# A change to a kernel

A Trainium2 kernel in Tile. Each change is traced through the code before it is run; then its result is given, and at the end why.

## The inputs

From the reference program:

~~~python
D_MODEL = 1024
BATCH = 1
SEQ = 1024
DEPTH = 2
DEC_BATCH = 1
DEC_SEQ = 32
PAST_LEN = 1024
CHUNK = 64
Q_BLOCK = 128
N_META = 16
RMS_EPS = 1e-6
NEG_INF = -1e30
HEAD_DIM = 64
GDN_HEADS = D_MODEL // 128
GDN_DK = 128
GDN_DV = 128
GDN_QKV = GDN_HEADS * (2 * GDN_DK + GDN_DV)
CONV_W = 4
SSM_WIDTH = D_MODEL // 2
SSM_GROUP = 16
SSM_GROUPS = SSM_WIDTH // SSM_GROUP
SSM_STATE = 64
FOX_HEADS = D_MODEL // 128
DIFF_HEADS = D_MODEL // 256
DIFF_V = 2 * HEAD_DIM
ROT_DIM = HEAD_DIM // 4
ROPE_THETA = 500000.0
FFN_HIDDEN = ((8 * D_MODEL + 3 * 256 - 1) // (3 * 256)) * 256
EVEN_PROJ_SIZES = (GDN_QKV, GDN_HEADS * GDN_DV, GDN_HEADS, GDN_HEADS, SSM_WIDTH)
EVEN_PROJ = sum(EVEN_PROJ_SIZES)
EVEN_MIX = GDN_HEADS * GDN_DV + SSM_WIDTH
ODD_PROJ_SIZES = (FOX_HEADS * HEAD_DIM,) * 3 + (FOX_HEADS,) + (2 * DIFF_HEADS * HEAD_DIM,) * 2 + (DIFF_HEADS * DIFF_V,)
ODD_PROJ = sum(ODD_PROJ_SIZES)
ODD_MIX = FOX_HEADS * HEAD_DIM + DIFF_HEADS * DIFF_V
~~~

The reference program's inputs, by name, type and shape:

~~~text
x_prompt: float32 [1, 1024, 1024]
x_sample: float32 [1, 32, 1024]
state_conv: float32 [1, 1, 3, 3072]
state_delta: float32 [1, 1, 8, 128, 128]
state_ssm_re: float32 [1, 1, 32, 64]
state_ssm_im: float32 [1, 1, 32, 64]
cache_fox_k: float32 [1, 1, 1024, 8, 64]
cache_fox_v: float32 [1, 1, 1024, 8, 64]
cache_fox_logf: float32 [1, 1, 1024, 8]
cache_diff_k: float32 [1, 1, 1024, 8, 64]
cache_diff_v: float32 [1, 1, 1024, 4, 128]
meta_tokens: float32 [16, 1024]
norm_mix: float32 [2, 1024]
norm_ffn: float32 [2, 1024]
norm_final: float32 [1024]
w_in_even: float32 [1, 1024, 4624]
w_out_even: float32 [1, 1536, 1024]
conv_w: float32 [1, 4, 3072]
gdn_a_log: float32 [1, 8]
gdn_dt_bias: float32 [1, 8]
gdn_out_norm: float32 [1, 128]
ssm_lambda_re: float32 [1, 32, 64]
ssm_lambda_im: float32 [1, 32, 64]
ssm_log_dt: float32 [1, 32]
ssm_b_re: float32 [1, 32, 64, 16]
ssm_b_im: float32 [1, 32, 64, 16]
ssm_c_re: float32 [1, 32, 16, 64]
ssm_c_im: float32 [1, 32, 16, 64]
ssm_d: float32 [1, 512]
ssm_glu_w: float32 [1, 512, 512]
ssm_glu_b: float32 [1, 512]
w_in_odd: float32 [1, 1024, 3080]
w_out_odd: float32 [1, 1024, 1024]
fox_f_bias: float32 [1, 8]
diff_lambda: float32 [1, 4, 64]
diff_out_norm: float32 [1, 128]
ffn_w1: float32 [2, 1024, 2816]
ffn_w3: float32 [2, 1024, 2816]
ffn_w2: float32 [2, 2816, 1024]
~~~

## The kernel

This version passes the check below. Parts that the changes do not touch are left out, as marked.

~~~python
import math
from contextlib import ExitStack
import numpy as np
import concourse.bacc as bacc, concourse.tile as tile, concourse.bass as bass
from concourse import mybir
F32 = mybir.dt.float32
F32R = mybir.dt.float32r
BF = mybir.dt.bfloat16
AF = mybir.ActivationFunctionType
OP = mybir.AluOpType
PSUM = bass.MemoryType.PSUM
T = 1072
CH = [(0, 360), (360, 720), (720, 1072)]
D = 1024
HID = 2816
SQ = 448
class Cx:
    pass
def tpool(tc, name, bufs=1, space=None, side=None):
    kw = {} if space is None else {"space": space}
    if side:
        kw["side"] = side
    return tc.tile_pool(name=name, bufs=bufs, reuse_waits="tile", **kw)
def f(ap):
    return ap.bitcast(F32)
def split(cx, src, h, l, scale=None, eng=None):
    nc = cx.nc
    if scale is None:
        nc.scalar.activation(h, src, AF.Copy)
        (eng or nc.vector).tensor_sub(l, src, f(h))
    else:
        nc.scalar.activation(h, src, AF.Copy, scale=scale)
        nc.vector.scalar_tensor_tensor(l, src, scale, f(h), op0=OP.mult, op1=OP.subtract)
def load_w(cx, src, n, pool=None, nm="", bufs=2, eng=None, sub=None):
# ... lines 35 to 40 left out
    raw = pool.tile([128, m], F32, name=nm + "wraw", bufs=bufs)
    (eng or nc.sync).dma_start(raw[:, :n], src)
    h = pool.tile([128, m], F32R, name=nm + "wh", bufs=bufs)
    l = pool.tile([128, m], F32R, name=nm + "wl", bufs=bufs)
    split(cx, raw[:, :n], h[:, :n], l[:, :n], eng=sub)
    return h, l
def load_wt(cx):
    return [cx.wp.tile([128, 1024], dt, name=n, bufs=2) for n, dt in (("wraw", F32), ("wh", F32R), ("wl", F32R))]
def mm3(cx, ps, w, mov, kt, M, c0, c1, start=True, stop=True):
    nc = cx.nc
    wh, wl = w
    for k in range(kt):
        a = wh[:, k * M:(k + 1) * M]
        b = wl[:, k * M:(k + 1) * M]
        h, l = mov[k]
        nc.tensor.matmul(ps, a, h[:, c0:c1], start=start and k == 0, stop=False)
        nc.tensor.matmul(ps, a, l[:, c0:c1], start=False, stop=False)
        nc.tensor.matmul(ps, b, h[:, c0:c1], start=False, stop=stop and k == kt - 1)
def norm_r(cx, acc, r, c0, c1, n=D, ps=None):
    nc = cx.nc
    p = cx.ps.tile([128, 512], F32, name="pm", bufs=cx.npm) if ps is None else ps
    accs = acc if isinstance(acc, list) else [acc]
    cuts = [(i, c, min(c + 128, c1)) for i, c in enumerate(range(c0, c1, 128))]
    q = p[:, 508:512]
    for i, a, b in cuts:
# ... lines 66 to 71 left out
    for i, a, b in cuts:
        nc.tensor.matmul(p[:, a - c0:b - c0], s[:b - a, i:i + 1].to_broadcast([b - a, 128]), cx.ident[:b - a, :b - a], start=True, stop=True)
    nc.scalar.activation(r[:, c0:c1], p[:, :c1 - c0], AF.Copy)
def sq_acc(cx, x, acc, k, c0, c1, eng=None):
    nc = cx.nc
    if k == 0:
        nc.scalar.activation(acc[:, c0:c1], x[:, c0:c1], AF.Square)
        return
    s = cx.sqt()[:, :c1 - c0]
    nc.scalar.activation(s, x[:, c0:c1], AF.Square)
    (eng or nc.gpsimd).tensor_add(acc[:, c0:c1], acc[:, c0:c1], s)
def open_psum(cx, first=True):
    if first:
        cx.pses = ExitStack()
        cx.pd = cx.pses.enter_context(tpool(cx.tc, "epm", space=PSUM))
    cx.psF = ExitStack()
    cx.ps = cx.psF.enter_context(tpool(cx.tc, "fps", space=PSUM))
    n = [0]
    def pmt():
        n[0] += 1
        return cx.ps.tile([128, 512], F32, name="pm", bufs=6) if n[0] % 4 else pm2(cx)
    cx.pmt = pmt
def pm2(cx):
    return cx.pd.tile([128, 512], F32, name="pm", bufs=2)
HN = T // 2
HC = HN // 2
PAIRS = (1, 2, 3, 0)
UNITS = (
# ... lines 100 to 102 left out
    [("us", n, 1) for n in ("T2", "T3", "T4")] + [("us", "T2", 2)] +
    [("u7", "T1", 1), ("u7", "T1", 2), ("u8", "T1", 3), ("u8", "T1", 0)] + [("u8", "B22", i) for i in PAIRS] +
    [("mv", n, 2) for n in ("T3", "T4")] + [("mv", "B11", i) for i in PAIRS] +
    [("mv", n, i) for i in (3, 0) for n in ("T2", "T3", "T4")] + [("mv", "B21", i) for i in PAIRS],
)
def open_fa(cx):
    cx.fA = ExitStack()
    pa = cx.fA.enter_context(tpool(cx.tc, "fa"))
    cx.slot = lambda nm, bufs, dt=F32: pa.tile([128, T], dt, name=nm, bufs=bufs)
def open_fb(cx, layer, more):
    cx.fB = ExitStack()
    pb = cx.fB.enter_context(tpool(cx.tc, "fb"))
    mk = dict(more, mv=lambda: cx.slot("mv", 16, F32R), ot=lambda: cx.slot("ot", 3, F32R),
              us=lambda: pb.tile([128, T], F32R, name="us", bufs=4 if layer else 9))
    kinds = [u[0] for u in UNITS[layer] if u[0] != "mv"]
    n = [0]
    def us():
        n[0] += 1
        return mk[kinds[(n[0] - 1) % 12]]()
    cx.us, cx.sab = us, lambda: pb.tile([128, T], F32, name="sab", bufs=4)
    B = {n: {} for n in ("B11", "B21", "B22", "T1", "T2", "T3", "T4")}
# ... lines 124 to 127 left out
def new_mov(cx):
    return [(cx.slot("mv", 16, F32R), cx.slot("mv", 16, F32R)) for k in range(8)]
def prep(cx, mov, gain, c0, c1):
    for k in range(8):
        split(cx, cx.X[k][:, c0:c1], mov[k][0][:, c0:c1], mov[k][1][:, c0:c1], scale=gain[:, k:k + 1])
def s_parts(cx, src, dst, scale=None, eng=None):
    split(cx, src, dst[:, :HN], dst[:, HN:], scale=scale, eng=eng)
# ... lines 135 to 147 left out
def s_block(cx, B, gain, nm):
    n0, n1 = slice(0, HN), slice(HN, T)
    h, n = {"B11": (0, n0), "B21": (4, n0), "T1": (0, None), "B22": (4, n1)}[nm]
    for i in PAIRS:
        x, g = cx.X[i + h], gain[:, i + h:i + h + 1]
        if n is None:
            d = cx.sab()[:, n0]
            cx.nc.vector.tensor_sub(d, x[:, n1], x[:, n0])
            s_parts(cx, d, B[nm][i], scale=g)
        else:
            s_parts(cx, x[:, n], B[nm][i], scale=g)
def s_all(cx, B, gain):
    s_early(cx, B, gain, 1)
    s_early(cx, B, gain, 2)
    s_block(cx, B, gain, "B11")
    s_early(cx, B, gain, 3)
    s_early(cx, B, gain, 0)
    for nm in ("B21", "T1", "B22"):
        s_block(cx, B, gain, nm)
def two(ap):
    return ap.rearrange("p (b n) -> p b n", b=2)
def quad(cx, raws, B, first, eng):
# ... lines 170 to 181 left out
    def product(w, nm, to):
        cx.nop += 1
        op = cx.wp.tile([128, 1024], F32R, name=("wh", "wl")[cx.nop % 2], bufs=2)
        split(cx, w, op[:, :512], op[:, 512:])
        new = to not in bank
        if new:
            bank[to] = cx.ps.tile([128, 1024], F32, name="pq", bufs=3)
# ... lines 189 to 210 left out
FG = [(4, 'mv'), (4, 'mv'), (6, 'us'), (5, 'mv'), (3, 'us')]
def ffn(cx, w1, w3, w2, B, chunks, done, out=None):
# ... lines 213 to 215 left out
    ud = cx.dp.tile([22, 128, T], F32, name="ud%d" % cx.nud)
    xk = cx.dp.tile([8, 128, T], F32, name="xk%d" % cx.nud)
# ... lines 218 to 221 left out
    with tpool(cx.tc, "sps", space=PSUM) as cx.ps:
        for t in range(0, 22, 2):
            wa = [cx.wp.tile([128, 1024], F32, name="wraw", bufs=2) for e in range(2)]
# ... lines 225 to 229 left out
            def gate(o, p):
                if t == 0:
                    for c in CH:
                        norm_r(cx, cx.acc, r, *c, ps=pm2(cx))
                v.tensor_mul(two(o), p, two(r[:, :HN]))
# ... lines 235 to 237 left out
            for o in (o1, o2):
                nc.scalar.activation(o, o, AF.Silu)
                g.tensor_mul(o, o, r)
            u1, u2 = quad(cx, wb, B, lambda o, p: v.tensor_mul(two(o), p, two(o1[:, :HN])), g if t else v)
            v.tensor_mul(u1[:, HN:], u1[:, HN:], o1[:, HN:])
            v.tensor_mul(u2, u2, o2)
            for e, u in enumerate((u1, u2)):
                nc.sync.dma_start(ud[t + e], u)
    cx.ps = None
    open_psum(cx, False)
    X = cx.X = cx.new_x()
    ht = 0
    for gi, (n, where) in enumerate(FG):
# ... lines 251 to 262 left out
        def w2m(m):
            return w2[m][:, ht * 128:(ht + n) * 128]
# ... lines 265 to 271 left out
        else:
            w = []
            for m in range(0, 8, 2):
                raw, h, l = ([cx.wp.tile([128, 1024], F32, name="wraw", bufs=2), cx.us(), cx.us()] if m < 6 else load_wt(cx))
# ... lines 276 to 290 left out
def setup(cx, tc, ctx):
    cx.tc, cx.nc = tc, tc.nc
    nc = tc.nc
    cx.cp = ctx.enter_context(tc.tile_pool(name="const", bufs=1))
    cx.wp = ctx.enter_context(tc.tile_pool(name="w", bufs=2))
    pass
    cx.ones = cx.cp.tile([128, 128], F32, name="ones")
    nc.vector.memset(cx.ones, 1.0)
    cx.eps = cx.cp.tile([128, 1], F32, name="eps")
    nc.vector.memset(cx.eps, 1e-6)
def setup2(cx, tc, ctx, I):
    nc = tc.nc
    cx.npm, cx.ngp = 4, 4
    cx.dp = ctx.enter_context(tc.tile_pool(name="dr", bufs=1, space=bass.MemoryType.DRAM))
    cx.ident = cx.cp.tile([128, 128], F32, name="ident")
    nc.gpsimd.dma_start(cx.ident, I['ident'])
    cx.gain = cx.cp.tile([128, 5, 8], F32, name="gain")
    nc.sync.dma_start(cx.gain, I['gains'])
    cx.accp = ctx.enter_context(tc.tile_pool(name="accp", bufs=1))
    cx.acc = cx.accp.tile([128, T], F32, name="acc")
    cx.xd = cx.dp.tile([8, 128, T], F32, name="xd")
    def open_x(side="right"):
        cx.xs = ExitStack()
        xp = cx.xs.enter_context(tpool(tc, "xp", 8, side=side))
        cx.cslot = lambda: xp.tile([128, T], F32, name="xslot", bufs=6)
        cx.sqt = lambda: xp.tile([128, SQ], F32, name="sq", bufs=2)
        cx.xraw = lambda: xp.tile([128, T], F32, name="xraw", bufs=2)
        cx.new_x = lambda: [cx.xraw() if k in (1, 5) else cx.cslot() for k in range(8)]
    cx.open_x = open_x
    cx.nud = cx.nop = 0
TG = 1104
GAP = 32
C0 = [0] + [80 + 128 * c for c in range(8)]
def cmul(eng, o, a, b, t, neg_im=False, alt=None):
    ar, ai = a
    br, bi = b
    alt = alt or eng
    alt.tensor_mul(t[1], ai, bi)
    eng.tensor_mul(t[0], ar, br)
    alt.tensor_mul(t[2], ai, br)
    eng.tensor_mul(o[1], ar, bi)
    eng.tensor_sub(o[0], t[0], t[1])
    if neg_im:
        eng.scalar_tensor_tensor(o[1], o[1], -1.0, t[2], op0=OP.mult, op1=OP.subtract)
    else:
        eng.tensor_add(o[1], o[1], t[2])
def softplus(cx, out, y, e, u):
    nc = cx.nc
    nc.scalar.activation(e, y, AF.Abs)
    nc.scalar.activation(e, e, AF.Exp, scale=-1.0)
    nc.vector.tensor_scalar_add(u, e, 1.0)
    nc.scalar.activation(out, u, AF.Ln)
    nc.vector.tensor_scalar(u, u, -1.0, 1e-30, op0=OP.add, op1=OP.max)
    nc.vector.reciprocal(u, u)
    nc.vector.tensor_mul(e, e, u)
    nc.vector.scalar_tensor_tensor(out, out, 1e-30, e, op0=OP.max, op1=OP.mult)
    nc.vector.scalar_tensor_tensor(out, y, 0.0, out, op0=OP.max, op1=OP.add)
def bc(ap, n):
    return ap.to_broadcast(list(ap.shape[:-1]) + [n]) if ap.shape[-1] == 1 else ap.unsqueeze(len(ap.shape)).to_broadcast(list(ap.shape) + [n])
def sincos(cx, tl, th, n):
    nc = cx.nc
    outs = []
    MAGIC = 12582912.0
# ... lines 354 to 358 left out
    for sh in (0.0, math.pi / 2):
        k, r = tl(n), tl(n)
        nc.vector.tensor_scalar(k, th, 1 / (2 * math.pi), sh / (2 * math.pi), op0=OP.mult, op1=OP.add)
        nc.vector.tensor_scalar_add(k, k, MAGIC)
# ... lines 363 to 366 left out
        if sh:
            nc.vector.tensor_scalar_add(r, r, sh)
        nc.vector.tensor_scalar(r, r, lim, -lim, op0=OP.min, op1=OP.max)
        nc.scalar.activation(r, r, AF.Sin)
        outs.append(r)
    return outs
SB = {'M': 1, 'D': 4, 'Y': 4, 'ys': 2, 'wU': 2}
NP = 4
class S5:
    def __init__(self, cx, I, O):
        self.cx, self.I, self.O = cx, I, O
        self.usc = cx.dp.tile([512, 8, 135], F32, name="usc")
        self.hsc = cx.dp.tile([16, 16, 2, 240], F32, name="hsc")
        self.ysc = cx.dp.tile([32, 16, 8, 135], F32, name="ysc")
    def wide(self, nm):
        return self.p.tile([128, 270 * NP], F32, name=nm, bufs=SB.get(nm, 1))
    def slot(self, nm):
        return self.p.tile([128, (144 if nm == "ca" else 270 if nm == "ys" else 136) * NP], F32, name="s" + nm, bufs=SB.get(nm, 2))
    def temps(self):
        return [self.p.tile([128, 576], F32, name="st", bufs=6) for x in range(3)]
    def params(self):
# ... lines 388 to 390 left out
        used = [0]
        def tl(*s):
            n = math.prod(s)
            t = cx.acc[:, used[0]:used[0] + n]
            used[0] += n
            if len(s) == 2:
                return t.rearrange("p (a b) -> p a b", a=s[0])
            return t if len(s) == 1 else t.rearrange("p (a b c) -> p a b c", a=s[0], b=s[1])
        prm = tl(5, 16)
        nc.gpsimd.dma_start(prm, I['s5p'])
        self.prm = prm
        lr, dt, mag, th = (tl(16) for i in range(4))
        li = prm[:, 1]
        v.tensor_scalar_min(lr, prm[:, 0], -1e-4)
# ... lines 405 to 407 left out
        v.tensor_mul(th, li, dt)
        sn, cs = sincos(cx, tl, th, 16)
        t = [tl(16) for i in range(3)]
        pw = tl(2, 16, 9)
        v.memset(pw[:, 0, :, 0:1], 1.0)
        v.memset(pw[:, 1, :, 0:1], 0.0)
        ar, ai = pw[:, 0, :, 1], pw[:, 1, :, 1]
        v.tensor_mul(ar, mag, cs)
        v.tensor_mul(ai, mag, sn)
        tt = tl(3, 16, 4)
        n = 1
        while n < 8:
            a = [pw[:, x, :, 1:1 + n] for x in range(2)]
            b = [pw[:, x, :, n:n + 1].to_broadcast([128, 16, n]) for x in range(2)]
            o = [pw[:, x, :, n + 1:2 * n + 1] for x in range(2)]
            cmul(v, o, a, b, [tt[:, x, :, :n] for x in range(3)])
            n *= 2
        self.pw = pw
        u = tl(2, 16)
        v.tensor_copy(u[:, 0], cs)
        v.tensor_copy(u[:, 1], sn)
        w = tl(2, 16)
        m8 = tl(16)
        v.tensor_mul(m8, mag, mag)
        v.tensor_mul(m8, m8, m8)
        v.tensor_mul(m8, m8, m8)
        for a, b in ((u, w), (w, u), (u, w)):
            cmul(v, [b[:, 0], b[:, 1]], [a[:, 0], a[:, 1]], [a[:, 0], a[:, 1]], t)
        v.tensor_mul(t[0], w[:, 0], w[:, 0])
        v.tensor_mul(t[1], w[:, 1], w[:, 1])
# ... lines 438 to 440 left out
        v.tensor_mul(w[:, 1], w[:, 1], t[0])
        self.u8, self.m8 = w, m8
        den, cc = tl(16), tl(2, 16)
        nr = tl(16)
        v.tensor_mul(t[0], lr, lr)
        v.tensor_mul(t[1], li, li)
# ... lines 447 to 458 left out
    def matrices(self):
        nc, p, cc = self.cx.nc, self.p, self.cc
        v = nc.vector
        def tl(nm, *s):
            return p.tile([128] + list(s), F32, name=nm)
        mats = tl("s5mat", 4, 16, 16)
        nc.gpsimd.dma_start(mats, self.I['s5m'])
        bb = tl("s5bb", 2, 16, 16)
        tb = [x[:, :256].rearrange("p (a b) -> p a b", a=16) for x in self.temps()]
        cmul(v, [bb[:, 0], bb[:, 1]], [cc[:, x].unsqueeze(2).to_broadcast([128, 16, 16]) for x in range(2)],
             [mats[:, 0], mats[:, 1]], tb)
        self.bb, self.cm = bb, mats
        bd = tl("s5bd", 2, 16, 32)
        v.memset(bd, 0.0)
        for x in range(2):
# ... lines 474 to 476 left out
    def powers(self, nm, M, ps, nd, neg):
        v = self.cx.nc.vector
        o = [self.slot(nm), self.slot(nm)]
        n = 4 * nd * 16
        f4 = lambda x, b: x[:, b * n:(b + 1) * n].rearrange("p (a d m) -> p a d m", a=4, d=nd)
        for b in range(NP // 4):
            t = self.temps()
            pb = slice(ps.start + 4 * b, ps.start + 4 * b + 4)
            A = [self.pw[:, x, pb, 0:nd].unsqueeze(3).to_broadcast([128, 4, nd, 16]) for x in range(2)]
            B = [M[:, x, pb].unsqueeze(2).to_broadcast([128, 4, nd, 16]) for x in range(2)]
            cmul(v, [f4(x, b) for x in o], A, B, [f4(x, 0) for x in t], neg_im=neg, alt=self.cx.nc.gpsimd)
        return o
    def tables(self, hf):
        cx, I = self.cx, self.I
        nc = cx.nc
        v, g = nc.vector, nc.gpsimd
        ps = slice(NP * hf, NP * hf + NP)
        ep = self.powers("Y", self.bb, ps, 8, False)
        P = [self.slot("P"), self.slot("P")]
        t = self.temps()
        Pv = [x.rearrange("p (a j) -> p a j", a=NP) for x in P]
        tv = [x[:, :NP * 64].rearrange("p (a j) -> p a j", a=NP) for x in t]
        v.memset(Pv[0][:, :, 5:6], 1.0)
        v.memset(Pv[1][:, :, 5:6], 0.0)
        for x in range(2):
            v.tensor_copy(Pv[x][:, :, 6:7], self.u8[:, x, ps].unsqueeze(2))
        n = 1
        while n < 130:
            m = min(n, 130 - n)
            a = [Pv[x][:, :, 6:6 + m] for x in range(2)]
            b = [Pv[x][:, :, 5 + n:6 + n].to_broadcast([128, NP, m]) for x in range(2)]
            o = [Pv[x][:, :, 6 + n:6 + n + m] for x in range(2)]
            cmul(v, o, a, b, [x[:, :, :m] for x in tv], alt=g if m > 16 else None)
            n += m
        for x in range(2):
            v.tensor_copy(Pv[x][:, :, 0:5], Pv[x][:, :, 5:10])
        M8 = self.slot("M")
        mv = M8.rearrange("p (a j) -> p a j", a=NP)
        g.tensor_copy(mv, self.m8[:, ps].unsqueeze(2).to_broadcast([128, NP, 136]))
        g.memset(mv[:, :, 0:1], 0.0)
        g.memset(mv[:, :, 5:6], 0.0)
        return ep, Pv, M8
    def tables2(self, hf):
        cx = self.cx
        pkt = self.pkt
        nc = cx.nc
        v, g = nc.vector, nc.gpsimd
        ps = slice(NP * hf, NP * hf + NP)
        ca = self.powers("ca", self.cm[:, 2:4], ps, 9, True)
        cav = [x.rearrange("p (a q) -> p a q", a=NP) for x in ca]
        dl = self.p.tile([32, NP, 16], F32, name="s5dl")
        v.tensor_mul(dl, self.dsk[:, ps].unsqueeze(2).to_broadcast([32, NP, 16]),
                     self.e16.unsqueeze(1).to_broadcast([32, NP, 16]))
        for b in range(NP // 4):
            hz = self.slot("ys")
            hv = hz[:32, :960].rearrange("p (a q) -> p a q", q=240)
            q0 = NP * hf + 4 * b
            v.memset(hv[:, :, 0:112], 0.0)
            hp = pkt()
# ... lines 536 to 543 left out
        T = self.wide("wT")
        Tv = T[:, :256 * NP].rearrange("p (a q) -> p a q", q=128)
        for st in range(8):
            d = 16 * (7 - st)
            nc.sync.dma_start(Tv[d:d + 16], self.hsc[:, ps, :, 112 - 16 * st:240 - 16 * st].rearrange("m a e q -> m (a e) q"))
        return cav, T
    def main(self, hf, tabs, tabs2):
# ... lines 551 to 553 left out
        pkt = self.pkt
        ep, Pv, M8 = tabs
        ps = slice(NP * hf, NP * hf + NP)
        US = self.wide("wU")
        uv = US.rearrange("p (g j) -> p g j", j=135)
        us3 = self.usc.rearrange("(g m) s j -> s m g j", m=16)
        for st in range(8):
            d = 16 * (7 - st)
            nc.sync.dma_start(uv[d:d + 16], us3[st, :, 2 * NP * hf:2 * NP * (hf + 1), :])
        D = [self.slot("D"), self.slot("D")]
        Dv = [x.rearrange("p (a j) -> p a j", a=NP) for x in D]
        for x in range(2):
            v.tensor_copy(Dv[x][:, :, 0:1], self.prm[:, 3 + x, ps].unsqueeze(2))
        for b in range(NP // 4):
            E = []
            for x in range(2):
# ... lines 570 to 572 left out
                e = self.p.tile([128, 512], F32, name="s5E", bufs=2)
                nc.scalar.activation(e, pt, AF.Copy)
                E.append(e)
            for q0 in (4 * b, 4 * b + 2):
                n = 2
                pp = []
                for x in range(2):
# ... lines 580 to 586 left out
                    pp.append(pt[:, :n * 135].rearrange("p (a j) -> p a j", a=n))
                c, sn = [Pv[x][:, q0:q0 + n, 1:136] for x in range(2)]
                Av, Bv = [t[:, :n * 135].rearrange("p (a j) -> p a j", a=n) for t in self.temps()[:2]]
                o = [Dv[x][:, q0:q0 + n, 1:136] for x in range(2)]
                v.tensor_mul(o[0], pp[0], c)
# ... lines 592 to 596 left out
        Y = [self.slot("Y"), self.slot("Y")]
        for x in range(2):
            v.tensor_tensor_scan(Y[x], M8, D[x], 0.0, op0=OP.mult, op1=OP.add)
        X = D
        Pf = [x.rearrange("p a j -> p (a j)") for x in Pv]
        for b in range(NP // 4):
            sl = slice(544 * b, 544 * b + 544)
            cmul(v, [X[0][:, sl], X[1][:, sl]], [Y[0][:, sl], Y[1][:, sl]], [x[:, sl] for x in Pf], [t[:, :544] for t in self.temps()], alt=g)
        Xv = Dv
        for x in range(2):
            for n, col in ((0, 135), (1, 4)):
                g.tensor_copy(self.sst[:, x, n, ps].unsqueeze(2), Xv[x][:, :, col:col + 1])
        cav, T = tabs2
        yd = self.ysc.rearrange("g m t j -> t m g j")
        for b in range(NP // 4):
            YS = self.slot("ys")
# ... lines 613 to 620 left out
            yv = YS[:, :1080].rearrange("p (g j) -> p g j", j=135)
            g0 = 2 * NP * hf + 8 * b
            for t in range(8):
                nc.scalar.dma_start(yd[t, :, g0:g0 + 8, :], yv[16 * t:16 * t + 16])
    def glu(self, mixd, pool):
        cx, I = self.cx, self.I
        nc = cx.nc
        def s(nm, bufs, dt=F32):
            return pool.tile([128, 1080], dt, name=nm, bufs=bufs)
# ... lines 630 to 652 left out
def even_layer(cx, ctx, I, O):
    nc, tc = cx.nc, cx.tc
    v, g, sc = nc.vector, nc.gpsimd, nc.scalar
    mixd = cx.dp.tile([12, 128, T], F32, name="mixd")
    qkvd = cx.dp.tile([24, 128, TG], F32, name="qkvd")
    zd = cx.dp.tile([8, 128, T], F32, name="zd")
    qkd = cx.dp.tile([8, 128, 1152], F32, name="qkd")
    invd = cx.dp.tile([8, 128, 1152], F32, name="invd")
    GR = [(0, 3), (3, 6), (6, 8)]
    def c3(x):
        return x[:, :1152].rearrange("p (c i) -> p c i", c=9)
    BK = [(0, 4), (4, 8), (8, 9)]
    with ExitStack() as es:
# ... lines 666 to 671 left out
        def gpt():
            return pb.tile([128, 512], F32, name="gp", bufs=4)
        def pkt():
            return pb.tile([128, 512], F32, name="pk", bufs=2)
        def pkt5():
            turn[0] += 1
            i = turn[0] % 6
            return gpt() if i < 4 else pkt()
        first = [pkt, gpt, pkt, gpt]
        def pmt():
            return first.pop()() if first else pm2(cx)
        def const(nm, key, shape, eng=nc.gpsimd):
            t = pool.tile(shape, F32, name=nm)
            eng.dma_start(t, I[key])
            return t
# ... lines 687 to 691 left out
        cst = pool.tile([128, 24, 6], F32, name="cst")
        with ExitStack() as esA:
# ... lines 694 to 697 left out
            def s0t(nm, bufs):
                return s0.tile([128, TG], F32, name=nm, bufs=bufs)
# ... lines 700 to 703 left out
            s5.sst = pool.tile([128, 2, 2, 16], F32, name="s5st")
            mov = [(mp.tile([128, T], F32R, name="mv"), mp.tile([128, T], F32R, name="mv")) for k in range(8)]
            accs = [s0t("acc", 2) for i in range(2)]
            xin = [s0t("xin", 8) for k in range(8)]
            r = cv.tile([128, T], F32, name="er", bufs=1)
# ... lines 709 to 728 left out
            def dense(src, M, evict):
                w = src if isinstance(src, tuple) else load_w(cx, src, 8 * M, sub=wsub[0])
                for c0, c1 in CH:
                    full = pmt()
                    pt = full[:M, :c1 - c0]
                    mm3(cx, pt, w, mov, 8, M, c0, c1)
                    if c1 == T and late:
                        late.pop(0)(full[:, 400:409])
                    evict(pt, c0, c1)
            late = []
            wsub = [None]
            def s5_input():
                for m in range(4):
                    u = cv.tile([128, TG], F32, name="cy", bufs=cx.ncy)
                    uv = u[:, :1080].rearrange("p (s j) -> p s j", s=8)
                    g.memset(uv[:, :, 4:5], 0.0)
                    def ev(pt, c0, c1):
                        for a, b in ((c0, min(c1, 32)), (max(c0, 32), c1)):
                            if a >= b:
                                continue
                            j0, j1 = a // 8 + (a >= 32), b // 8 + (b > 32)
                            v.tensor_mul(uv[:, :, j0:j1], pt[:, a - c0:b - c0].rearrange("p (j s) -> p s j", s=8),
                                         r[:, a:b].rearrange("p (j s) -> p s j", s=8))
                    dense(I['wie'][m], 128, ev)
                    g.dma_start(s5.usc[m * 128:(m + 1) * 128].rearrange("c s j -> c (s j)"), u[:, :1080])
            gcd = cx.dp.tile([8, TG], F32, name="gcd")
            ba = s0t("ga", 4)
            g.memset(ba[:40], 0.0)
            def ev(pt, c0, c1):
                for a, b in ((c0, min(c1, 32)), (max(c0, 32), c1)):
                    if a < b:
                        o = GAP * (a >= 32)
                        v.tensor_mul(ba[:40, a + o:b + o], pt[:, a - c0:b - c0], r[:40, a:b])
# ... lines 762 to 766 left out
            ea = pool.tile([40, 1], F32, name="ea")
# ... lines 768 to 778 left out
            stats = pool.tile([128, 9, 40], F32, name="stats")
# ... lines 780 to 783 left out
            egt = pool.tile([128, 9, 8], F32, name="egt")
            sc.activation(egt, stats[:, :, 32:40], AF.Exp)
            sm_all = pool.tile([128, 8, 8, 9], F32, name="gsm")
            smalls = [(sm_all[:, :, h], pool.tile([128, 10], F32, name="egl", bufs=8)) for h in range(8)]
            def tok_tile(i, tile_i):
                pre = cv.tile([128, TG + 3], F32, name="pre", bufs=2)
                g.tensor_copy(pre[:, 0:3], cstate[:, i])
                g.memset(pre[:, 35:67], 0.0)
                def ev(pt, c0, c1):
                    for a, b in ((c0, min(c1, 32)), (max(c0, 32), c1)):
                        if a < b:
                            o = 3 + GAP * (a >= 32)
                            v.tensor_mul(pre[:, a + o:b + o], pt[:, a - c0:b - c0], r[:, a:b])
# ... lines 797 to 799 left out
                y = cv.tile([128, TG], F32, name="cy", bufs=cx.ncy)
# ... lines 801 to 808 left out
                    def norms(st):
                        for c in range(9):
                            nc.tensor.matmul(st[:, c:c + 1], pre[:, C0[c]:C0[c] + 128], cx.ones[:, 0:1], start=True, stop=True)
                        v.tensor_copy(sm[:, n], st)
                    late.append(norms)
                return y
            def qkv(n, h):
                sc.dma_start(qkvd[8 * n + h], tok_tile(8 * n + h, 4 + 4 * h + n))
            def zgate(h):
                z = cv.tile([128, TG], F32, name="cy", bufs=cx.ncy)
                def ev(pt, c0, c1):
                    v.tensor_mul(z[:, c0:c1], pt, r[:, c0:c1])
                dense(I['wie'][4 + 4 * h + 3], 128, ev)
                sc.activation(z[:, :T], z[:, :T], AF.Silu)
                sc.dma_start(zd[h], z[:, :T])
            def pre_head(h, nd):
                k, q, gcr = s1t("kq", 3), s1t("kq", 3), s1t("gcr", 2)
                nc.sync.dma_start(k[:, :TG], qkvd[8 + h])
                nc.sync.dma_start(q[:, :TG], qkvd[h])
                nc.sync.dma_start(gcr[:, :TG], gcd[h:h + 1].to_broadcast([128, TG]))
                sm, egl = smalls[h]
                nk, nq, rk, rq = sm[:, 0], sm[:, 1], sm[:, 2], sm[:, 3]
# ... lines 831 to 837 left out
                DT = s1t("N", 4)
                Dv = c3(DT)
                for c in range(9):
                    v.scalar_tensor_tensor(Dv[:, c], gcr[:, C0[c]:C0[c] + 128], gct[:, c:c + 1], mneg[:, int(c > 0)],
                                           op0=OP.subtract, op1=OP.min)
                sc.activation(kds, kds, AF.Exp)
                sc.activation(DT, DT, AF.Exp)
# ... lines 845 to 851 left out
                for c in range(0, 9, 2):
                    p = pkt()
                    for d in range(c, min(c + 2, 9)):
                        ks = k[:, C0[d]:C0[d] + 128]
                        o = (d - c) * 256
                        nc.tensor.matmul(p[:, o:o + 128], ks, ks, start=True, stop=True)
                        nc.tensor.matmul(p[:, o + 128:o + 256], ks, q[:, C0[d]:C0[d] + 128], start=True, stop=True)
                    for d in range(c, min(c + 2, 9)):
                        o = (d - c) * 256
                        v.scalar_tensor_tensor(qv[:, d], p[:, o + 128:o + 256], rk[:, d:d + 1], Dv[:, d], op0=OP.mult, op1=OP.mult)
# ... lines 862 to 870 left out
            def substitute(nd, xd, n):
                NB, XB = (st1.tile([128, 1024], F32, name=nm, bufs=1)[:n] for nm in ("NB", "XB"))
                TB = st1.tile([128, 256], F32, name="TB", bufs=2)
# ... lines 874 to 878 left out
                for j in range(31):
                    m = 31 - j
                    t = TB[:n, :m * (j + 1)].rearrange("p (i a) -> p i a", i=m)
                    g.tensor_mul(t, nbv[:, j, j + 1:32].unsqueeze(2).to_broadcast([n, m, j + 1]),
                                 xbv[:, j:j + 1, 0:j + 1].to_broadcast([n, m, j + 1]))
                    g.tensor_sub(xbv[:, j + 1:32, 0:j + 1], xbv[:, j + 1:32, 0:j + 1], t)
                nc.sync.dma_start(xd.rearrange("h c b i a -> (h c b) (i a)"), XB)
            def inverse(h, Nv, xd):
                X = c3(s1t("iv", 4))
# ... lines 888 to 890 left out
                ZT = s1t("iv", 4)
# ... lines 892 to 895 left out
                for c in R4:
# ... lines 897 to 900 left out
                    ms[c] = st1.tile([128, 512], F32, name="ms", bufs=3)
                    sc.activation(ms[c], p, AF.Copy)
                for c in R4:
                    p = gpt()
                    for d in range(2):
                        M, MT = ms[c][:, d * 256:d * 256 + 128], ms[c][:, d * 256 + 128:d * 256 + 256]
                        nc.tensor.matmul(p[:, d * 128:d * 128 + 128], MT, M, start=True, stop=True)
                        nc.tensor.matmul(p[:, 256 + d * 128:256 + d * 128 + 128], M, Zv[:, c + d], start=True, stop=True)
                    m2[c] = st1.tile([128, 256], F32, name="m2", bufs=3)
# ... lines 910 to 920 left out
            def group(n):
                a, b = GR[n]
                while late:
                    late.pop(0)(pkt()[:, :9])
                for i in range(2):
                    sc.activation(sm_all[:, i, a:b], sm_all[:, i, a:b], AF.Sqrt, bias=cx.eps)
                    v.reciprocal(sm_all[:, 2 + i, a:b], sm_all[:, i, a:b])
                nd = cx.dp.tile([b - a, 9, 4, 32, 32], F32, name="ndr%d" % n)
                xd = cx.dp.tile([b - a, 9, 4, 32, 32], F32, name="xdr%d" % n)
                return nd, xd, [pre_head(h, nd[h - a]) for h in range(a, b)]
            def group2(n, st):
                nd, xd, N = st
                a, b = GR[n]
                substitute(nd, xd, 36 * (b - a))
            def group3(n, st):
                nd, xd, N = st
                a, b = GR[n]
                for h in range(a, b):
                    inverse(h, N[h - a], xd[h - a])
# ... lines 940 to 942 left out
            def s1t(nm, bufs):
                return st1.tile([128, 1152], F32, name=nm, bufs=bufs)
            G = {}
# ... lines 946 to 956 left out
            with ExitStack() as es5:
                s5.p = es5.enter_context(tpool(tc, "s5"))
                s5.pkt = pkt5
                s5.matrices()
                for hf in range(16 // NP):
                    s5.main(hf, s5.tables(hf), s5.tables2(hf))
                g.dma_start(O['ssm'], s5.sst)
# ... lines 964 to 971 left out
        ps = es.enter_context(tpool(tc, "bps", space=PSUM))
        def rct(p):
            return ps.tile([128, 512], F32, name="rc" + p, bufs=2)
        s5.pmt = lambda: pm2(cx)
        with ExitStack() as esG:
            s5.glu(mixd, esG.enter_context(tpool(tc, "glu", side="right")))
# ... lines 978 to 980 left out
        def gpt():
            return ps.tile([128, 512], F32, name="bg", bufs=2)
        def bslot(nm, bufs):
            return bp.tile([128, 1152], F32, name=nm, bufs=bufs)
        def recur(h):
            sm, egl = smalls[h]
            nk, nq, rk, rq, Pm, kds = (sm[:, i] for i in (0, 1, 2, 3, 4, 6))
            P = "ab"[h % 2]
# ... lines 989 to 998 left out
            for a, b in BK:
# ... lines 1000 to 1003 left out
                for c in range(a, b):
                    sc.activation(c3(ke)[:, c], pv[:, c - a], AF.Copy, scale=egt[:, c, h:h + 1])
                v.tensor_mul(c3(kd)[:, a:b], pv, kds[:, a:b].unsqueeze(2).to_broadcast([128, b - a, 128]))
                p = gpt()
                for c in range(a, b):
# ... lines 1009 to 1018 left out
            q0 = bp.tile([128, 128], F32, name="q0" + P)
# ... lines 1020 to 1023 left out
            ss = bp.tile([128, 9], F32, name="oss" + P)
            S = None
            Ss = bp.tile([128, 128], F32, name="Ss", bufs=2)
            nc.sync.dma_start(Ss, I['sdelta'][h])
            for c in range(9):
# ... lines 1029 to 1035 left out
                vn = bp.tile([128, 128], F32, name="vn" + P, bufs=2)
                v.tensor_scalar_mul(vn, p, Pm[:, c:c + 1])
                p2 = bank[:, 128:256]
                Sn = bp.tile([128, 128], F32, name="S" + P, bufs=3)
                if c == 0:
# ... lines 1041 to 1045 left out
                    Sn = bp.tile([128, 128], F32, name="S" + P, bufs=3)
# ... lines 1047 to 1057 left out
                jk = bp.tile([128, 128], F32, name="jk" + P)
                sc.activation(jk, ov[:, c], AF.Square, accum_out=ss[:, c:c + 1])
                S = Sn
# ... lines 1061 to 1080 left out
            z = xp.tile([128, T], F32, name="zr")
# ... lines 1082 to 1089 left out
        def load_mix(k, tiles):
            raw, h, l = tiles()
            nc.sync.dma_start(raw, mixd[k])
            split(cx, raw, h, l)
            return h, l
        def rtiles():
            return [xp.tile([128, T], d, name="r" + n, bufs=b) for n, d, b in (("raw", F32, 1), ("h", F32R, 4), ("l", F32R, 4))]
        def ltiles():
            return cx.slot("ot", 3), cx.slot("mv", 16, F32R), cx.slot("mv", 16, F32R)
# ... lines 1099 to 1112 left out
        for m in range(5):
            out_part([m], [(mvs, 0)], lambda: cx.pd.tile([128, 512], F32, name="pm", bufs=2), False)
# ... lines 1115 to 1122 left out
LP = 1040
NPD = 6
ORD = [1, 5, 2, 6, 3, 7, 0, 4]
LAM_INIT = 0.8 - 0.6 * math.exp(-0.3)
def cumsum(cx, tp, x, rows, nb, bs, out):
# ... lines 1128 to 1130 left out
    one = tp.tile([8, 1056], F32, name="cs1", bufs=1)
# ... lines 1132 to 1134 left out
    tot = tp.tile([8, 64], F32, name="cs2", bufs=1)
    off = tp.tile([8, 64], F32, name="cs3", bufs=1)
# ... lines 1137 to 1142 left out
def odd_layer(cx, mov, I, O):
# ... lines 1144 to 1146 left out
    qs = {n: dp.tile([8, 64, T], F32, name="dr" + n) for n in ("qf", "kf", "qd", "kd")}
    vs = {n: dp.tile([4, 128, T], F32, name="dr" + n) for n in ("vf", "vd")}
    cA = {n: dp.tile([128, T], F32, name="drA" + n) for n in ("qd", "kd")}
    cB = {n: dp.tile([128, T], F32, name="drB" + n) for n in ("qd", "kd")}
    bp = dp.tile([8, LP], F32, name="drbp")
    bsm = dp.tile([8, 1056], F32, name="drbs")
    mixd = dp.tile([8, 128, T], F32, name="mixo")
# ... lines 1154 to 1158 left out
    with cx.fA:
        r = cx.acc
        cx.xs.close()
        def dense(src, M, out, scale=None, norm=False):
            w = load_w(cx, src, 8 * M)
            for c0, c1 in CH:
                pt = cx.pmt()[:M, :c1 - c0]
                mm3(cx, pt, w, mov, 8, M, c0, c1)
                if norm:
                    norm_r(cx, cx.acc, r, c0, c1, ps=cx.pmt())
                if scale is None:
                    v.tensor_mul(out[:, c0:c1], pt, r[:M, c0:c1])
                else:
                    v.scalar_tensor_tensor(out[:, c0:c1], pt, scale, r[:M, c0:c1], op0=OP.mult, op1=OP.mult)
        def out_t():
            return cx.slot("ot", 3)
# ... lines 1175 to 1196 left out
        def rope(nm):
            A = cx.slot("r", 1)
            nc.sync.dma_start(A, cA[nm])
            B = out_t()
            nc.sync.dma_start(B, cB[nm])
            C = out_t()
            nc.sync.dma_start(C, I['rope'][0])
            v.tensor_mul(A, A, C)
            S = out_t()
# ... lines 1206 to 1212 left out
        with ExitStack() as es1:
# ... lines 1214 to 1216 left out
            fb = tp.tile([8, 1], F32, name="fb")
            g.dma_start(fb, I['ffb'])
            f, a, b, c = (tp.tile([8, 1080], F32, name="f%d" % i) for i in range(4))
            dense(I['wf'], 8, f[:, :T], norm=True)
            cx.pmt = lambda: cx.ps.tile([128, 512], F32, name="pm", bufs=6)
# ... lines 1222 to 1234 left out
            def finish(t, src):
                m = tp.tile([128, 32], F32, name="smx", bufs=2)
                v.tensor_copy(m, src)
                g.dma_start(mixd[t][:, 0:32], m)
# ... lines 1239 to 1246 left out
        cx.ps = esP.enter_context(tpool(tc, "aps", space=PSUM))
# ... lines 1248 to 1250 left out
        def pmt():
            turn.append(0)
            if len(turn) % 2 or cx.ntr2:
                return cx.ps.tile([128, 512], F32, name="pm", bufs=1)
            return cx.pS.tile([128, 512], F32, name="pm2", bufs=1)
        cx.pmt = pmt
        at = Attention(cx, esF.enter_context(tpool(tc, "at", side="right")), I, qs, vs, bp, bsm, mixd)
        wd = at.wd = dp.tile([4, 18, 128], F32, name="drw")
# ... lines 1259 to 1267 left out
    xd2 = dp.tile([8, 128, T], F32, name="xd2")
# ... lines 1269 to 1271 left out
    m7p, m7 = m7, [m7.tile([128, T], F32R, name="u7", bufs=2) for e in range(2)]
    def out_w(m, k0, k1):
        return load_w(cx, I['woo'][m][:, 128 * k0:128 * k1], 128 * (k1 - k0))
    with ExitStack() as es:
        hi = es.enter_context(tpool(tc, "at3", side="right"))
        cx.pS = es.enter_context(tpool(tc, "apsd", space=PSUM, side="right"))
        def parts(k, slots):
            raw = hi.tile([128, T], F32, name="oraw", bufs=2)
            nc.sync.dma_start(raw, mixd[k])
            if k < 4:
                w = hi.tile([128, T], F32, name="oraw", bufs=2)[:, :LP]
                for e in range(2):
                    src = wd[k].rearrange("(e i) p -> e (i p)", e=2)[e:e + 1, :LP]
                    nc.sync.dma_start(w[64 * e:64 * e + 64], src.to_broadcast([64, LP]))
                g.tensor_mul(raw[:, 32:], raw[:, 32:], w)
            h, l = (slots(n) for n in "hl")
            split(cx, raw, h, l)
            return h, l
        def beside():
            mix = [parts(k, lambda n: hi.tile([128, T], F32R, name="mx" + n, bufs=4)) for k in range(4)]
            yield
            for m in ORD:
                x = hi.tile([128, T], F32, name="oraw", bufs=2)
# ... lines 1295 to 1309 left out
        more = {n: (lambda p=p, n=n, b=b: p.tile([128, T], F32R, name=n, bufs=b)) for p, n, b in ((m7p, "u7", 2), (m8, "u8", 6))}
# ... lines 1311 to 1324 left out
    B = open_fb(cx, 1, more)
    s_all(cx, B, cx.gain[:, 3])
    return esM, B
QF = [(128 * i, 128) for i in range(8)] + [(1024, 16)]
QD = [(0, 16)] + [(16 + 128 * i, 128) for i in range(8)]
# ... lines 1330 to 1344 left out
LO = ("identb", "lo", "mkb", "dg", "dl", "lam", "opair", "araw", "aQ", "aKh", "aKl", "V", "mixt", "mxd", "smd", "zero")
class Attention:
    def __init__(self, cx, pool, I, qs, vs, bp, bsm, mixd, hi=None):
        self.hi = hi or pool
        self.cx, self.pool, self.I, self.qs, self.vs, self.bp, self.bsm, self.mixd = cx, pool, I, qs, vs, bp, bsm, mixd
        self.ev = 0
        self.nmix = 2
    def masks(self):
        nc = self.cx.nc
        self.identb = self.t([128, 128], "identb", 1, BF)
        nc.vector.tensor_copy(self.identb, self.cx.ident)
        mkf = self.t([128, 384 if self.QT is QF else 256], "lo", 1)[:, :256].rearrange("p (a q) -> p a q", a=2)
        nc.gpsimd.dma_start(mkf, self.I['amask'])
        self.mkb = self.t([128, 2, 128], "mkb", 1, BF)
        nc.vector.tensor_copy(self.mkb, mkf)
    def t(self, shape, nm, bufs, dt=F32):
        return (self.pool if nm in LO else self.hi).tile(shape, dt, name=nm, bufs=bufs)
    def trt(self):
        self.tn = getattr(self, "tn", 0) + 1
        if self.cx.ntr2 and self.tn % (2 + self.cx.ntr2) >= 2:
            return self.cx.pS.tile([128, 512], F32, name="trS", bufs=self.cx.ntr2)
        return self.cx.ps.tile([128, 512], F32, name="tr", bufs=2)
    def pot(self):
        return self.cx.ps.tile([128, 512], F32, name="po", bufs=1)
    def load_v(self, nm):
        nc = self.cx.nc
        V = self.t([128, 9, 512], "V", 1)
        nc.gpsimd.memset(V[:, 8], 0.0)
        for t in range(4):
            raw = self.t([128, T], "mixt", self.nmix)
            nc.sync.dma_start(raw, self.vs[nm][t])
            put_v(self.cx, V, raw, t, self.trt)
        return V
    def load_map(self, qd, kd, m, bufs):
        nc = self.cx.nc
        q = self.t([128, T], "araw", 1)[:, :LP]
        Q, Kh, Kl = (self.t([128, LP], n, bufs, F32R) for n in ("aQ", "aKh", "aKl"))
        for e in range(2):
            nc.sync.dma_start(q[64 * e:64 * e + 64], qd[m][:, 32:T])
            nc.sync.dma_start(f(Kl[64 * e:64 * e + 64]), kd[m][:, 32:T])
        nc.scalar.activation(Q, q, AF.Copy)
        nc.gpsimd.tensor_sub(Q[64:128], q[64:128], f(Q[64:128]))
        nc.scalar.activation(Kh, f(Kl), AF.Copy)
        nc.gpsimd.tensor_sub(Kl, f(Kl), f(Kh))
        return Q, Kh, Kl
    def score(self, pt, mp, i, mask, k0, n):
        nc = self.cx.nc
        Q, Kh, Kl = mp
        q0, nq = self.QT[i]
        lhs = Q[:, q0:q0 + nq]
        a, b = max(q0, k0), k0 + n
        nc.tensor.matmul(pt, lhs, Kh[:, k0:k0 + n], start=True, stop=False)
        if a < b:
            nc.tensor.matmul(pt[:, a - k0:b - k0], self.identb[:nq, :nq], self.mkb[:nq, mask, a - q0:b - q0], start=False, stop=False)
        nc.tensor.matmul(pt, lhs, Kl[:, k0:k0 + n], start=False, stop=True)
    def transposed(self, P, nq, L, p_of, tag, bufs):
# ... lines 1401 to 1403 left out
        for a in range(0, nk, 4):
# ... lines 1405 to 1408 left out
            PT = self.t([128, 4, 128], tag, bufs)
# ... lines 1410 to 1417 left out
    def ptile(self, bufs):
        return self.t([128, LP if self.QT is QF else 1152], "P", bufs)
    def pad(self, P, nq, L):
        Lr = (L + 127) // 128 * 128
        if Lr > L:
            self.cx.nc.gpsimd.memset(P[:nq, L:Lr], 0.0)
# ... lines 1424 to 1442 left out
    def sample(self, kind, gi, finish, pst):
# ... lines 1444 to 1448 left out
        for e in range(2):
            pr = 2 * gi + e
            K = self.t([128, 1056], "sK", 2)
            nc.sync.dma_start(K[:, :1024], I['ckT'][kind, pr])
            nc.sync.dma_start(K[:, 1024:1056], qs[kn][2 * pr:2 * pr + 2].rearrange("h d t -> (h d) t")[:, 0:32])
            Q = self.t([128, 64], "sQ", 2)
# ... lines 1455 to 1466 left out
        P = self.t([128, 1152], "sP", 1) if kind == 0 else self.ptile(NPD)
        sm = self.t([128, 6], "sms", 2)
        nm, sums, w = sm[:, 0:1], sm[:, 3:4], sm[:, 4:5]
        for n, (k0, k1) in enumerate(((0, 512), (512, 1024), (1024, 1056))):
            S = pst()[:, :k1 - k0]
# ... lines 1472 to 1492 left out
        PT = self.transposed(P, 128, 1056, pst, "sPT" if kind == 0 else "PT", 3 if kind == 0 else 4)
# ... lines 1494 to 1519 left out
    def fox_v(self, t):
# ... lines 1521 to 1524 left out
        V = self.t([128, 9, 2, 128], "VS", 2, F32R)
# ... lines 1526 to 1533 left out
    def fox(self, nS):
# ... lines 1535 to 1539 left out
        for hp in range(4):
            for e in range(2):
# ... lines 1542 to 1545 left out
                if e == 0:
                    V = self.fox_v(hp)
# ... lines 1548 to 1550 left out
                for i0 in range(0, 9, 3):
                    P = []
# ... lines 1553 to 1582 left out
    def exp_rows(self, mp, i, mask, bias, nm, sums, nP, nS):
        nc = self.cx.nc
        q0, nq = self.QT[i]
        L = q0 + nq
        P = self.ptile(nP)
        for k0 in range(0, L, 512):
            n = min(512, L - k0)
            S = self.cx.pS.tile([128, 512], F32, name="S", bufs=nS)[:nq, :n]
# ... lines 1591 to 1595 left out
    def diff(self, last, nS, beside):
# ... lines 1597 to 1615 left out
        V = None
        od = self.t([128, 4, 32], "od", 1)
        for h in range(4):
            if h > 1:
                self.sample(1, h - 2, lambda t, src: v.tensor_copy(od[:, t], src),
                            lambda: cx.ps.tile([128, 512], F32, name="pm", bufs=cx.npm))
# ... lines 1622 to 1625 left out
            if V is None:
                V = self.load_v("vd")
# ... lines 1628 to 1630 left out
            for i in range(9):
# ... lines 1632 to 1634 left out
                L = q0 + nq
# ... lines 1636 to 1645 left out
                PT = self.transposed(P1, nq, L, self.trt, "PT", 4)
# ... lines 1647 to 1668 left out
    def sample_out(self, od, dg, last):
# ... lines 1670 to 1675 left out
        p = cx.ps.tile([128, 512], F32, name="pm", bufs=cx.npm)[:, :128]
# ... lines 1677 to 1684 left out
def tiles(W):
    K, N = W.shape
    return np.ascontiguousarray(W.reshape(K // 128, 128, N // 128, 128).transpose(2, 1, 0, 3).reshape(N // 128, 128, K))
def cols(W):
    K, M = W.shape
    return np.ascontiguousarray(W.reshape(K // 128, 128, M).transpose(1, 0, 2).reshape(128, -1))
def pairs(a):
    s = a.shape[2:]
    a = a.reshape(16, 2, 64, *s)
    return np.moveaxis(a, 0, 2).reshape(128, 16, *s)
def pack(i):
    A = np.ascontiguousarray
# ... lines 1697 to 1699 left out
    W = i['w_in_even'][0]
# ... lines 1701 to 1726 left out
    a['e16'] = np.tile(np.eye(16, dtype=np.float32), (2, 1))
# ... lines 1728 to 1741 left out
def pack_odd(i, a):
    A = np.ascontiguousarray
    W = i['w_in_odd'][0]
# ... lines 1745 to 1753 left out
    a['rope'] = np.stack([np.tile(np.concatenate([c, c]), (8, 1)), np.tile(np.concatenate([-s, s]), (8, 1))]).astype(np.float32)
# ... lines 1755 to 1763 left out
CHF = [(0, 448), (448, 816), (816, T)]
OUTS = {
# ... lines 1766 to 1768 left out
def program(tc, I, O):
    with ExitStack() as ctx:
# ... lines 1771 to 1776 left out
        B = open_fb(cx, 0, {})
        s_all(cx, B, cx.gain[:, 2])
        mov = []
        def to_odd(c0, c1):
            if not mov:
                mov.extend(new_mov(cx))
            prep(cx, mov, cx.gain[:, 1], c0, c1)
# ... lines 1784 to 1786 left out
        def final(c0, c1):
            if not r:
                r.append(cx.slot("mv", 16))
            norm_r(cx, cx.acc, r[0], c0, c1, ps=cx.pmt())
            for k in range(8):
                x, g, rc = cx.X[k][:, c0:c1], cx.gain[:, 4, k:k + 1], r[0][:, c0:c1]
                if 0 < c0 and (k >= 5 or c1 < T):
                    nc.scalar.activation(x, x, AF.Copy, scale=g)
                    nc.gpsimd.tensor_mul(x, x, rc)
                else:
                    nc.vector.scalar_tensor_tensor(x, x, g, rc, op0=OP.mult, op1=OP.mult)
                (nc.sync, nc.scalar)[k % 2].dma_start(O['y'][k][:, c0:c1], x)
# ... lines 1799 to 1801 left out
def kernel(**inputs):
    from concourse.bass_utils import run_bass_kernel_spmd
    inputs = {k: np.asarray(v) for k, v in inputs.items()}
    arrays = pack_odd(inputs, pack(inputs))
    nc = bacc.Bacc("TRN2", target_bir_lowering=False, num_devices=1)
    I = {n: nc.dram_tensor(f"in_{n}_dram", a.shape, mybir.dt.from_np(a.dtype), kind="ExternalInput").ap()
         for n, a in arrays.items()}
    O = {n: nc.dram_tensor(f"out_{n}_dram", s, F32, kind="ExternalOutput").ap() for n, s in OUTS.items()}
    with tile.TileContext(nc, schedule_with_timeline_sim=True) as tc:
        program(tc, I, O)
    res = run_bass_kernel_spmd(nc, [{f"in_{n}_dram": a for n, a in arrays.items()}], core_ids=[0]).results[0]
    return unpack({n: np.asarray(res[f"out_{n}_dram"]) for n in OUTS})
def unpack(o):
    A = np.ascontiguousarray
    y = o['y'].reshape(1024, T).T
    cv = o['conv'].transpose(2, 1, 0).reshape(6, 3072)
    s = o['ssm'].reshape(2, 64, 2, 2, 16).transpose(2, 3, 4, 0, 1).reshape(2, 2, 1, 1, 32, 64)
    out = [A(y[48:])[None], A(y[:32])[None], A(cv[:3])[None, None], A(cv[3:])[None, None],
           A(o['delta'][0])[None, None], A(o['delta'][1])[None, None],
           A(s[0, 0]), A(s[0, 1]), A(s[1, 0]), A(s[1, 1])]
    for n, sh in (('foxk', (8, 64)), ('foxv', (8, 64)), ('logf', (8,)), ('diffk', (8, 64)), ('diffv', (4, 128))):
        t = A(o[n].reshape(-1, T).T)
        out += [t[32:].reshape(1, 1, 1040, *sh), t[:32].reshape(1, 1, 32, *sh)]
    return tuple(out)
~~~

## The check

Each version is built for the chip and then run in the instruction-level simulator with its race detector on. The run must end, and the outputs must be finite and agree with the reference within bounds. A version can fail by a data race, a semaphore race, a deadlock, NaN or inf, wrong values, a read of memory that it has not written, or a refusal by the build. The simulator fills memory that was never written with NaN and refuses most reads of bytes that still belong to an earlier tile. Tile gives a tile its slot at its first write; tiles of one tag take their slots in the order in which the code first writes them, while other ready work may be reordered; a deadlock over slots is found when the kernel is built. The race detector takes semaphore waits and drains, with what follows from them, as order. Queue order serves between TensorE's matmuls and transposes, except in the row-tile case below; on another engine it does not order a compute instruction's write after an earlier compute instruction's read, whatever the distance. It also counts as data races, when nothing orders them, two engines on one PSUM bank and 32-partition quadrant, reads included; two matmuls from different row tiles of one tiling mode into one bank and quadrant; and two Pool instructions in which different Q7 cores both read or both write the same 16 partitions, the cores being counted from each operand's start partition. A wait on an engine's compute instruction covers its earlier compute instructions. Most reads of SBUF or PSUM bytes last written under another tensor's name are refused, padding included.

## Change 1, to the kernel above

~~~diff
--- before.py
+++ after.py
@@ -372,6 +372,7 @@
     return outs
 SB = {'M': 1, 'D': 4, 'Y': 4, 'ys': 2, 'wU': 2}
 NP = 4
+PL, PH = 26, 5
 class S5:
     def __init__(self, cx, I, O):
         self.cx, self.I, self.O = cx, I, O
@@ -474,6 +475,22 @@
             v.tensor_copy(bd[0:64, x, :, 0:16], bb[0:64, x])
             v.tensor_copy(bd[64:128, x, :, 16:32], bb[64:128, x])
         self.bd = bd
+        self.lo, self.hi = lo, hi = tl("s5lo", 2, 16, PL), tl("s5hi", 2, 16, PH)
+        tv = [x[:, :256].rearrange("p (a k) -> p a k", a=16) for x in self.temps()]
+        for x in (lo, hi):
+            v.memset(x[:, 0, :, 0:1], 1.0)
+            v.memset(x[:, 1, :, 0:1], 0.0)
+        v.tensor_copy(lo[:, :, :, 1], self.u8)
+        def grow(y, n, end):
+            while n + 1 < end:
+                m = min(n, end - 1 - n)
+                cmul(v, [y[:, x, :, n + 1:n + 1 + m] for x in range(2)], [y[:, x, :, 1:1 + m] for x in range(2)],
+                     [y[:, x, :, n:n + 1].to_broadcast([128, 16, m]) for x in range(2)], [x[:, :, :m] for x in tv])
+                n += m
+        grow(lo, 1, PL)
+        cmul(v, [hi[:, x, :, 1:2] for x in range(2)], [lo[:, x, :, 1:2] for x in range(2)],
+             [lo[:, x, :, PL - 1:PL] for x in range(2)], [x[:, :, :1] for x in tv])
+        grow(hi, 1, PH)
     def powers(self, nm, M, ps, nd, neg):
         v = self.cx.nc.vector
         o = [self.slot(nm), self.slot(nm)]
@@ -495,19 +512,12 @@
         P = [self.slot("P"), self.slot("P")]
         t = self.temps()
         Pv = [x.rearrange("p (a j) -> p a j", a=NP) for x in P]
-        tv = [x[:, :NP * 64].rearrange("p (a j) -> p a j", a=NP) for x in t]
-        v.memset(Pv[0][:, :, 5:6], 1.0)
-        v.memset(Pv[1][:, :, 5:6], 0.0)
-        for x in range(2):
-            v.tensor_copy(Pv[x][:, :, 6:7], self.u8[:, x, ps].unsqueeze(2))
-        n = 1
-        while n < 130:
-            m = min(n, 130 - n)
-            a = [Pv[x][:, :, 6:6 + m] for x in range(2)]
-            b = [Pv[x][:, :, 5 + n:6 + n].to_broadcast([128, NP, m]) for x in range(2)]
-            o = [Pv[x][:, :, 6 + n:6 + n + m] for x in range(2)]
-            cmul(v, o, a, b, [x[:, :, :m] for x in tv], alt=g if m > 16 else None)
-            n += m
+        tv = [x[:, :NP * 136].rearrange("p (a j) -> p a j", a=NP) for x in t]
+        f4 = lambda x: x.rearrange("p a (i k) -> p a i k", k=PL)
+        cmul(v, [f4(Pv[x][:, :, 5:135]) for x in range(2)],
+             [self.hi[:, x, ps].unsqueeze(3).to_broadcast([128, NP, PH, PL]) for x in range(2)],
+             [self.lo[:, x, ps].unsqueeze(2).to_broadcast([128, NP, PH, PL]) for x in range(2)],
+             [f4(x[:, :, :130]) for x in tv])
         for x in range(2):
             v.tensor_copy(Pv[x][:, :, 0:5], Pv[x][:, :, 5:10])
         M8 = self.slot("M")
~~~

### Trace

1. Hunks in the diff's order.
 - Hunk 1 adds `PL, PH = 26, 5`.
 - Hunk 2, in `matrices`, adds two tiles in the `s5` pool: `s5lo` [128, 2, 16, 26] and `s5hi` [128, 2, 16, 5]. It also takes one more set of three `st` temps and adds Vector-engine `cmul` calls that fill both tables from `self.u8`.
 - Hunk 3, in `tables`, removes the two memsets at column 5, the copies into column 6, and the doubling loop over columns 7 and up (Vector with Pool as `alt`). One `cmul` into `Pv[x][:, :, 5:135]` replaces them, and `tv` widens to `NP * 136`.
 - No PSUM, no explicit semaphores, no DMA.

2. Do the names in hunk 2 bind properly? `self.lo, self.hi = lo, hi = tl(...), tl(...)` gives the one pair to both target lists. `tl` there is `p.tile([128] + list(s), F32, name=nm)`, so the shapes are as in step 1. The default of `tpool` is one buffer, and each name is made once, so no slot is contended.

3. Who writes `lo` before it is read? Power 0 comes from `v.memset(x[:, 0, :, 0:1], 1.0)` and `v.memset(x[:, 1, :, 0:1], 0.0)`. Power 1 comes from `v.tensor_copy(lo[:, :, :, 1], self.u8)`: destination [128, 2, 16], and source `w = tl(2, 16)`, the same shape. `grow(lo, 1, 26)` then runs as follows.
 - n=1: m = min(1, 24) = 1, writes column 2 from columns 1 and 1.
 - n=2: m=2, writes 3 and 4.
 - n=4: m=4, writes 5 to 8.
 - n=8: m=8, writes 9 to 16.
 - n=16: m = min(16, 9) = 9, writes 17 to 25. Then n=25, and 26 < 26 is false.

 Column n+j gets power j times power n, which is right, and 0 to 25 are all written. The largest m is 9, inside the 16 columns of `tv`.

4. And `hi`? Column 1 is `lo` column 1 times `lo` column `PL - 1` = 25, hence u8^26. `grow(hi, 1, 5)`: n=1 writes column 2; n=2 has m = min(2, 2) = 2 and writes 3 and 4; n=4 stops. Column i holds u8^(26i) for i = 0 to 4. The values are sound.

5. Could a temp be overwritten too early? `st` has `bufs=6`; `matrices` now takes three for `tb` and three for `tv`, exactly six. The next `temps()`, in `powers`, reuses the `tb` slots, whose last users are the earlier `cmul` for `bb`. Tile tracks that reuse, and no later line shown reads `tb`. No cycle arises here.

6. Operand legality of the new `cmul` in `tables`. The output `f4(Pv[x][:, :, 5:135])` has 130 columns split into 5 × 26: [128, 4, 5, 26], partition plus three free dims. `hi` broadcasts its last dim, `lo` its middle dim, both fp32 in SBUF starting at partition 0. `powers` uses operands of the same rank. The temp view is 4 × 136 = 544 columns of a 576-column tile. All are Vector instructions with SBUF inputs from partition 0, so the quadrant hang does not apply.

7. Does removing Pool from the build lose an order? The former `alt=g` steps were ordered by Tile's dependency tracking, and the new writes are all Vector and tracked likewise. Nothing else relied on them in printed lines.

8. Space: `s5lo` is 2·16·26·4 = 3328 bytes per partition and `s5hi` is 2·16·5·4 = 640, together 3968. The total cannot be formed, because pools of `even_layer` are declared in left-out lines. This remains an unsettled risk of refusal.

9. Do the new writes cover what the old ones covered? Each `P` slot is 136 columns per a, from `136) * NP`. The old code wrote column 5 and column 6, then `6 + n:6 + n + m` up to n = 130.
 - First trip: n=1, m=1, column 7.
 - n=2: columns 8 and 9.
 - n=64: m=64, columns 70 to 133.
 - Last trip: n=128, m = min(128, 2) = 2, columns 134 and 135.

 So the old coverage was columns 5 to 135, powers 0 to 130. The new one writes 5 to 134: at i=4, k=25 the power is 129, at column 134. Column 135 gets nothing from the product.

10. Is column 135 filled elsewhere? The only other printed write to `Pv` in `tables` is `v.tensor_copy(Pv[x][:, :, 0:5], Pv[x][:, :, 5:10])`, columns 0 to 4. All of `tables` is printed, and it returns `Pv` straight afterwards. The memsets on `mv` touch the `sM` tile, a different one.

11. Is column 135 read? In `main`, `c, sn = [Pv[x][:, q0:q0 + n, 1:136] for x in range(2)]` includes index 135, and `v.tensor_mul(o[0], pp[0], c)` reads it into `Dv` column 135. Later `Pf` flattens `Pv` and `sl = slice(0, 544)` reads every column again. Column 135 is then exported, via `((0, 135), (1, 4))`, into `self.sst`. It is live data: 4 columns up to index 4 for the short sequence and 130 chunks at 6 to 135 for the long one need power 130. Left-out lines of `main` could write it only between the `pkt = self.pkt` unpacking and this read. Lines 551 to 553 precede `ep, Pv, M8 = tabs`, and 570 to 572 and 580 to 586 sit in the E and `pp` loops; their contents are unseen.

12. What lies in those bytes? At hf=0 the two `sP` slots are used for the first time inside the `s5` pool. The bytes are either never written at all, hence NaN fill, or left by a tile of a pool closed earlier, whose reading is refused. On later passes the earlier `P` tiles of the slot have no value there either. This happens on every schedule, since no timing can supply the column.

13. Weighing: the tables, temps and operands of hunk 2 hold. The certain fault is that 5 × 26 = 130 entries replace 131, leaving column 135 of both `P` tiles unwritten while the first `tensor_mul` of `main` at hf=0 reads it. A build refusal for 3968 extra bytes is possible but unproven. The forecast is a refused read of unwritten or foreign bytes, with NaN in an output as the nearest alternative.

Verdict before the run: it reads memory that it has not written, or goes out of bounds (chance of passing: 3 in 100).

### Result

The version read memory that it had not written, or went out of bounds.

~~~text
RuntimeError: Attempt to read data for sbuf tensor sP_4220 (id: 308) accessed memory that's potentially conflicting with
  - N_2566 (line 954, 
~~~

## Trying a fix

Steps 9 to 12 found this: `sP_4220` (id 308) is a `P` slot whose column 135 nothing writes, and `N_2566` (line 954, where the message is cut) names the earlier tile on those bytes. The repair must supply power 130, from columns 134 and 6.

~~~diff
--- before.py
+++ after.py
@@ -519,4 +519,6 @@
              [self.lo[:, x, ps].unsqueeze(2).to_broadcast([128, NP, PH, PL]) for x in range(2)],
              [f4(x[:, :, :130]) for x in tv])
+        cmul(v, [Pv[x][:, :, 135:136] for x in range(2)], [Pv[x][:, :, 134:135] for x in range(2)],
+             [Pv[x][:, :, 6:7] for x in range(2)], [x[:, :, :1] for x in tv])
         for x in range(2):
             v.tensor_copy(Pv[x][:, :, 0:5], Pv[x][:, :, 5:10])
~~~

Column 134 holds power 129 and column 6 power 1, so the added product writes power 130 into column 135 of both tiles, and all 136 columns are then defined. It takes no new tile and reuses `tv` under tracked dependencies. The failing version was already built, so the 3968 bytes fit. What remains is a fault hidden behind this read, or a rounding or scheduling surprise; both look small. Chance of passing: 90 in 100.

The patched version passed the check.

The pass confirms that power 130 in column 135 was all the check lacked, and that the two new tables build and give values within bounds; the patched version was not run on a chip. The patch cures the fault. It gives up a little of the change: the last power takes a second `cmul`, dependent on the product, on Vector. No other printed place needs mending.

## Why change 1 failed

The rule comes from the check's statement: most reads of bytes that still belong to an earlier tile are refused. Before the change, the doubling loop's last trip, n=128 with m=2, protected the read by filling columns 134 and 135. A chip would be harmed: column 135 holds leftover data, enters the recurrence and is exported to `self.sst` via `((0, 135), (1, 4))`.

The trace in hindsight. Step 9 decided it, and steps 10 and 11 closed it. Step 12 left two cases open, never-written bytes or an earlier tile's; the message settles the second. Step 8's doubt about 3968 extra bytes is settled too: the version reached the simulator, and the patched version, which adds no tile, passed. Step 11 noted unseen lines of `main`; the refusal shows that they did not fill the column before the read.

To carry over. When a doubling loop is replaced by a product of two small tables, compare the first and last column written by each and match them against every reader's slice; 5 × 26 does not cover 131 entries.
